# A change to a kernel

A Trainium2 kernel in raw Bass. Each change is traced through the code before it is run; then its result is given, and at the end why.

## The inputs

From the reference program:

~~~python
D_MODEL = 1024
BATCH = 1
SEQ = 256
DEPTH = 2
HEAD_DIM = 64
A_HEADS = 8
B_HEADS = 4
C_HEADS = 4
A_WIDTH = A_HEADS * HEAD_DIM
B_WIDTH = B_HEADS * HEAD_DIM
C_WIDTH = C_HEADS * HEAD_DIM
MIX_WIDTH = A_WIDTH + B_WIDTH + C_WIDTH
MOBA_BLOCK = 256
MOBA_TOPK = 3
MOBA_QCHUNK = 128
RET_CHUNK = 256
MLSTM_CHUNK = 128
PAD_MULT = 256
CONV_K = 4
RMS_EPS = 1e-6
HEAD_NORM_EPS = 1e-5
ROPE_BASE = 10000.0
SPLIT_SIZES = [A_WIDTH] * 4 + [B_WIDTH] * 4 + [C_WIDTH] * 5 + [C_HEADS, C_HEADS]
N_IN = sum(SPLIT_SIZES)
DEPTH_2 = 1
GRID_W = 64
D_MIX = D_MODEL
N_Q_HEADS = 8
N_KV_HEADS = 2
GQA_GROUP = N_Q_HEADS // N_KV_HEADS
ATTN_W = N_Q_HEADS * HEAD_DIM
KV_W = N_KV_HEADS * HEAD_DIM
LRU_W = D_MIX - ATTN_W
LRU_BLOCKS = 8
LRU_BW = LRU_W // LRU_BLOCKS
LRU_C = 8.0
CONV_W = 4
CONV_PAD_L = 2
ROPE_THETA = 10000.0
ROPE_HALF = HEAD_DIM // 2
Q_BLOCK = 128
N_EXPERTS = 32
TOP_K = 4
D_FF = D_MODEL
SWIGLU_ALPHA = 1.702
SWIGLU_LIMIT = 7.0
MOE_BLOCK = 256
NORM_EPS = 1e-5
def setup_inputs(seed=0):
    out = dict(first_inputs(seed))
    for name, value in second_inputs(seed + 1).items():
        if name != "x":
            out[name + "_2"] = value
    return out
def setup_inputs(seed=0):
    import zlib
    import numpy as np
    out = dict(_drawn_inputs(seed))
    spreads = {}
    factors = {'b_gate_2': 8.0, 'b_up_2': 24.172, 'b_down_2': 8.0}
    for name, (base, spread) in spreads.items():
        noise = np.random.default_rng([zlib.crc32(name.encode()), seed]).standard_normal(out[name].shape)
        drawn = base * np.exp(spread * noise) if base else spread * noise
        out[name] = __import__('jax').numpy.asarray(drawn.astype(out[name].dtype))
    for name, factor in factors.items():
        out[name] = (out[name] * factor).astype(out[name].dtype)
    return out
~~~

## The kernel

This version passes the check below. Parts that the changes do not touch are left out, as marked.

~~~python
from contextlib import ExitStack
import numpy as np
import concourse.bass as bass
from concourse import mybir
F32 = mybir.dt.float32
BF16 = mybir.dt.bfloat16
I32 = mybir.dt.int32
U32 = mybir.dt.uint32
ALU = mybir.AluOpType
ACT = mybir.ActivationFunctionType
AX = mybir.AxisListType.X
P = 128
D = 1024
S = 256
TC = S // P
KC = D // P
HD = 64
DEPTH = 2
# ... lines 19 to 21 left out
LRU = 512
LC = LRU // P
Q_HEADS, KV_HEADS = 8, 2
E = 32
TOPK = 4
T = 64
SLOTS = 6
SLOT = 4096
CAUSAL = 3 * P
LRU_C, SWIGLU_ALPHA, SWIGLU_LIMIT = 8.0, 1.702, 7.0
RMS_EPS, HEAD_EPS, NORM_EPS = 1e-6, 1e-5, 1e-5
SCALE = HD ** -0.5
# ... lines 34 to 40 stand in the diff
TR_L, PJ_L, SC_L = 16, 18, 27
ARG_L, RES_L, POW_L = 8, 11, 3
PJ_0, OUT_0 = 5, 1
STEPS_L = 106
MAIN_STEPS, PRE_STEPS, EX_STEPS = 6, 1, 8
# ... lines 46 to 54 stand in the diff
    t = {}
    t["ident"] = np.eye(P, dtype=f)
    t["ones"] = np.ones((P, P), f)
# ... lines 58 to 78 left out
    for name, fn in (("rope_cos", np.cos), ("rope_sin", np.sin)):
        cols = []
        for c in range(TC):
            tok = 128 * c + p
# ... lines 83 to 90 left out
    at, pos = {}, 0
    for k, v in t.items():
        at[k] = (pos, v.shape[1])
        pos += v.shape[1]
    return np.concatenate([v.astype(f) for v in t.values()], 1), at
def build(nc, ins, out):
    consts_at = ins["consts_at"]
    ctx = ExitStack()
    with ctx:
        def sb(name, shape, dt=F32):
            return ctx.enter_context(nc.sbuf_tensor(name, shape, dt))
        def sem(name):
            return ctx.enter_context(nc.semaphore(name))
        ring = sb("ring", [P, SLOTS, SLOT])
# ... lines 105 to 108 left out
        ident, ones = K("ident"), K("ones")
        x = sb("x", [P, TC, D])
        xn = sb("xn", [P, TC, D])
        hT = sb("hT", [P, KC, S])
        yT = hT
# ... lines 114 to 120 left out
        roww = sb("roww", [P, D])
        qkw = sb("qkw", [P, 2, HD])
        brout = sb("brout", [P, E])
        small = sb("small", [P, 256])
        wr = sb("wr", [P, KC, E])
        mem1 = sb("mem1", [P, 8 * S])
# ... lines 127 to 136 left out
        eB = sb("eB", [P, TC, 256])
# ... lines 138 to 155 left out
        xc, sq2 = four(mem3[:, 0:4 * S]), four(mem3[:, 4 * S:8 * S])
        flat2 = lambda a: a[:, :, :].rearrange("p c n -> p (c n)")
        gate = [[four(mem1[:, 0:4 * S]), four(mem1[:, 4 * S:8 * S])], [four(flat2(vA)), four(flat2(vgB))]]
        decay2 = [agT, eg]
        gel = four(xn_flat[:, 0:4 * S])
        lru_w = mem5[:, 0:2048].rearrange("p (u n) -> p u n", u=16)
        p2 = mem5[:, 0:2048].rearrange("p (h n) -> p h n", h=4)
        qk = mem4[:, 0:1280].rearrange("p (c h d) -> p c h d", c=TC, h=Q_HEADS + KV_HEADS)
        v2 = vC[:, :, :, :].rearrange("p c h d -> p (c h d)")[:, 0:2 * P].rearrange("p (c n) -> p c n", c=TC)
        rot1 = xn_flat[:, 1024:1664].rearrange("p (h d) -> p h d", d=HD)
        rot2 = mem2[:, 0:640].rearrange("p (h d) -> p h d", d=HD)
# ... lines 167 to 173 stand in the diff
        top_at = sb("top_at", [P, TC, 8], U32)
        n_more, n_before = sb("n_more", [P, E], I32), sb("n_before", [P, E], I32)
        at = [0]
# ... lines 177 to 181 left out
        logits, mask, expL, gates, half_gates = (piece(TC, E) for _ in range(5))
# ... lines 183 to 191 left out
        gT, gTx = mem5[:, 1024:1280], mem5[:, 1280:1536]
        sel = mem5[:, 1536:1664].rearrange("p (c n) -> p c n", c=TC)
        selg = mem5[:, 1664:1920].rearrange("p (c n) -> p c n", c=TC)
# ... lines 195 to 200 stand in the diff
        params_in, roww_in = sem("params_in"), sem("roww_in")
        w_in_slot = [sem(f"w_in_slot{i}") for i in range(SLOTS)]
        w_used = sem("w_used")
# ... lines 204 to 209 stand in the diff
        out_ready = sem("out_ready")
        act_arg, act_res = sem("act_arg"), sem("act_res")
        pow_arg, pow_res = sem("pow_arg"), sem("pow_res")
        probs_ready = sem("probs_ready")
        rows_ready = sem("rows_ready")
        qkC_ready, rotB_ready = sem("qkC_ready"), sem("rotB_ready")
        yC_ready, yB_ready, agT_done = sem("yC_ready"), sem("yB_ready"), sem("agT_done")
        fills = sem("fills")
        dve_step = sem("dve_step")
        ex_step = sem("ex_step")
        xc_ready, lru_w_in, lru_w_zero = sem("xc_ready"), sem("lru_w_in"), sem("lru_w_zero")
        qk_ready, lru_ready, y2_ready = sem("qk_ready"), sem("lru_ready"), sem("y2_ready")
        bias_zero, bias_in, bdown_in, wr_in = sem("bias_zero"), sem("bias_in"), sem("bdown_in"), sem("wr_in")
        mask_ready, gates_ready, count_ready = sem("mask_ready"), sem("gates_ready"), sem("count_ready")
        out_done = sem("out_done")
        ex = {n: sem("ex_" + n) for n in
              ("sel", "xs", "xs_out", "xt", "xt_out", "gu", "gc", "eg", "h", "ht", "ht_out", "y", "y_out",
               "selg", "gt", "gt_out", "o", "acc", "pe", "dve", "act", "bsel")}
        class Steps:
            def __init__(self, eng, s, base=0):
                self.eng, self.s, self.base, self.n = eng, s, base, 0
            def go(self, i):
                i.then_inc(self.s, 1)
                self.n += 1
            def wait(self):
                self.eng.wait_ge(self.s, self.base + self.n)
            def do(self, i):
                self.go(i)
                self.wait()
# ... lines 239 to 241 left out
        def _(sp):
# ... lines 243 to 250 left out
            def slot_free(turn, l):
# ... lines 252 to 255 left out
                else:
                    sp.wait_ge(pj_ready, l * PJ_L + [1, 3, 5, 0, 0, 1][turn])
                sp.sem_inc(load_begun, 1)
# ... lines 259 to 273 left out
            def load_expert(e, free):
                for turn, (name, h) in enumerate(EXPERT_LOADS):
                    free(turn)
                    src = ins[name][0, e, 512 * h:512 * h + 512, :]
                    load(turn, ring[:, turn, :], src.rearrange("a (p c) n -> p (a c n)", p=P))
            def free_of_block2(turn):
                if turn < 4:
                    sp.wait_ge(pj_ready, PJ_0 + DEPTH * PJ_L + [2, 4, 14, 16][turn])
                else:
                    sp.wait_ge(out_ready, OUT_0 + DEPTH + 1)
            load_expert(slice(0, 1), free_of_block2)
            with sp.Fori(0, E - 1) as e:
                def free_of_expert(turn):
                    sp.wait_ge(w_used, e * EXPERT_TURNS + (turn + 1))
                    sp.sem_inc(load_begun, 1)
                load_expert(bass.ds(e + 1, 1), free_of_expert)
            sp.wait_ge(x_ready, DEPTH + 5)
            sp.dma_start(out[0].rearrange("(c p) d -> p c d", p=P), xn[:, :, :]).then_inc(out_done, 16)
            sp.wait_ge(out_done, 16)
        @block.gpsimd
        def _(pool):
            def load(dst, src, s):
                pool.dma_start(dst, src).then_inc(s, 16)
            load(wr[:, :, :], ins["w_router_2"][0].rearrange("(k p) n -> p k n", p=P), wr_in)
            load(roww[:, :], ins["final_norm_w"].partition_broadcast(P), roww_in)
            pool.memset(vC[:, :, :, HD:HD + 1], 1.0).then_inc(fills, 1)
            minus_half = small[:, 224:256]
            pool.memset(minus_half, -0.5).then_inc(fills, 1)
            def power(n, count):
                pool.wait_ge(pow_arg, count)
                pool.tensor_tensor(small[:, 32:32 + n], small[:, 0:n], minus_half[:, 0:n], ALU.pow).then_inc(pow_res, 1)
# ... lines 305 to 307 left out
            pool.wait_ge(fills, 2)
            with pool.Fori(0, DEPTH) as l:
                for i, n in enumerate((2, 8, 8)):
                    power(n, l * POW_L + (i + 1))
            base_pow = DEPTH * POW_L
            pow_count = [base_pow]
# ... lines 314 to 334 stand in the diff
            load(bias[0:E, 0, :], ins["b_gate_2"][0], bias_in)
            load(bias[0:E, 1, :], ins["b_up_2"][0], bias_in)
            load(bdown[:, :], ins["b_down_2"][0], bdown_in)
            power2(2)
            pool.wait_ge(xn_ready, DEPTH + 2)
# ... lines 340 to 342 left out
        def _(act):
            A = nc.scalar.activation
            def load(dst, src, s, **kw):
                act.dma_start(dst, src, **kw).then_inc(s, 16)
            for l in range(DEPTH):
                r = N_ROWS1 * l
                load(rows[r:r + 8, :], ins["norm_w"][l].rearrange("(c p) -> c p", p=P), params_in)
                load(rows[r + 8:r + 24, :], ins["conv_w"][l].rearrange("t (c p) -> (t c) p", p=P), params_in)
                load(rows[r + 24:r + 28, :], ins["conv_b"][l].rearrange("(c p) -> c p", p=P), params_in)
# ... lines 352 to 358 stand in the diff
                 allow_slow_non_contiguous=True)
            load(hw_all[:, :, 0, :], ins["ret_norm_w"].partition_broadcast(P), params_in)
            load(hw_all[:, :, 1, :], ins["mlstm_norm_w"].partition_broadcast(P), params_in)
            load(qkw[:, 0, :], ins["q_norm_g_2"][0].partition_broadcast(P), params_in)
            load(qkw[:, 1, :], ins["k_norm_g_2"][0].partition_broadcast(P), params_in)
# ... lines 364 to 373 stand in the diff
                    act.wait_ge(pj_ready, l * PJ_L + (PJ_0 + u + 1))
                    return PJ[u % 4]
                def used(i):
                    i.then_inc(pj_used, 1)
                def arg(n):
                    act.wait_ge(act_arg, l * ARG_L + n)
                def result(i):
                    i.then_inc(act_res, 1)
                def softmax_exp(pair):
                    arg(5 + pair)
                    for h in (2 * pair, 2 * pair + 1):
                        for j, (a, b) in enumerate(((0, P), (P, CAUSAL))):
                            n = 2 * (h % 4) + j
# ... lines 387 to 393 stand in the diff
                    used(A(eC[:, c, 256:512], b[:, 0:256], ACT.Tanh, scale=0.5))
                for c in range(2):
# ... lines 396 to 439 left out
            def arg2():
                n_arg[0] += 1
                act.wait_ge(act_arg, n_arg[0])
            def unit2(u):
                act.wait_ge(pj_ready, DEPTH * PJ_L + PJ_0 + u + 1)
                return PJ[u % 4]
            def used2(i):
                i.then_inc(pj_used, 1)
            act.wait_ge(lru_w_zero, 1)
            for g, name in enumerate(("lru_wa_2", "lru_wi_2")):
                for d in range(2):
# ... lines 451 to 468 stand in the diff
                        b = unit2(4 + 4 * d + 2 * g + h)
                        for j in range(2):
                            c = 2 * h + j
# ... lines 472 to 492 stand in the diff
                    for c in range(TC):
                        n = 2 * j + c
                        i = A(p2[:, 2 * (pair % 2) + j, S * c:S * (c + 1)], SC[j][:, S * c:S * (c + 1)], ACT.Exp,
# ... lines 496 to 502 stand in the diff
            i.then_inc(act_res, 1)
            act.sem_inc(ex["y_out"], 1)
# ... lines 505 to 507 left out
            A(as_chunks(xs_sb), by_chunk(XS[:, :]), ACT.Copy).then_inc(ex["xs_out"], 1)
            act.wait_ge(count_ready, 2)
            with act.Fori(0, E) as e:
                first = act.value_load(n_before[0:1, bass.ds(e, 1)], min_val=0, max_val=16)
                more = act.value_load(n_more[0:1, bass.ds(e, 1)], min_val=0, max_val=3)
                with act.If(more > 0):
                    with act.Fori(0, more) as b:
# ... lines 515 to 518 left out
                        A(as_chunks(xs_sb), by_chunk(XS[:, :]), ACT.Copy).then_inc(ex["act"], 1)
                        dve_at(3)
                        A(tanh_g, g_sb, ACT.Tanh, scale=SWIGLU_ALPHA / 2).then_inc(ex["act"], 1)
                        pe_at(4)
                        A(hT_sb, HTB[:, :], ACT.Copy).then_inc(ex["act"], 1)
                        pe_at(5)
                        A(yx_sb, YB[:, :], ACT.Copy).then_inc(ex["act"], 1)
                act.wait_ge(ex["gc"], e + 1)
                A(tanh_g, g_sb, ACT.Tanh, scale=SWIGLU_ALPHA / 2).then_inc(ex["eg"], 1)
                act.wait_ge(ex["xs"], e + 2)
                A(as_chunks(xs_sb), by_chunk(XS[:, :]), ACT.Copy).then_inc(ex["xs_out"], 1)
                act.wait_ge(ex["ht"], e + 1)
                A(hT_sb, HTB[:, :], ACT.Copy).then_inc(ex["ht_out"], 1)
# ... lines 532 to 538 stand in the diff
            tp = nc.tensor.transpose
            def arrived(slot, n):
# ... lines 541 to 553 left out
            def causal_scores(b, stationary, moving, r):
                mm(b[:, 0:S], stationary[r:r + HD, 0:P], moving[r:r + HD, :], start=True, stop=True)
                return mm(b[:, S:CAUSAL], stationary[r:r + HD, P:S], moving[r:r + HD, P:S], start=True, stop=True,
                          skip_group_check=True)
            pe.sem_inc(pj_ready, PJ_0)
            pe.sem_inc(out_ready, OUT_0)
            pe.wait_ge(params_in, 16 * N_PARAM_LOADS)
            pe.wait_ge(ident_in, 16)
            tp(TR[1][:, 0:N_ROWS], rows[0:N_ROWS, :], ident[0:N_ROWS, 0:N_ROWS]).then_inc(tr_ready, 1)
            with pe.Fori(0, DEPTH) as l:
# ... lines 564 to 582 left out
                def a_scores(pair):
                    u = [6, 10, 12, 15][pair]
                    banks = [sc(u), sc(u + 1)]
# ... lines 586 to 672 left out
                for c in range(2):
                    b = sc(18 + c)
                    for j in range(2):
                        i = mm(b[:, S * j:S * (j + 1)], K("swap"), rawB[:, 2 * c + j, :], start=True, stop=True,
                               skip_group_check=True)
# ... lines 678 to 693 left out
                for c in range(TC):
                    for h in range(B_HEADS):
                        o = b[:, 256 * c + HD * h:256 * c + HD * (h + 1)]
                        lhs = [sB[:, h, 0:P]] if c == 0 else [sB[:, h, P:S], sB[:, h, S:CAUSAL]]
                        for s, w in enumerate(lhs):
                            i = mm(o, w, vgB[:, s, HD * h:HD * (h + 1)], start=(s == 0), stop=(s == len(lhs) - 1),
                                   skip_group_check=True)
# ... lines 701 to 710 left out
                pe.wait_ge(tr_used, l * TR_L + 14)
# ... lines 712 to 721 left out
                i.then_inc(tr_ready, 1)
                pe.wait_ge(tr_used, l * TR_L + 17)
                out_rows(4, yT[:, 0, :])
                out_rows(5, yT[:, 1, :], last=True).then_inc(out_ready, 1)
            tr_n = [1 + DEPTH * TR_L]
            def tr2():
                pe.wait_ge(tr_used, tr_n[0] - 1)
                tr_n[0] += 1
                return TR[tr_n[0] % 2]
            def pj2(u):
# ... lines 732 to 745 stand in the diff
                slot, n = g, IN2_GROUPS[g][1]
                arrived(slot, DEPTH * in_loads[slot] + 1)
                w = slot_cols(slot, n)
                for j in range(2):
# ... lines 750 to 758 stand in the diff
                b = pj2(4 + u)
                for j in range(2):
                    i = mm(b[:, S * j:S * (j + 1)], lru_w[:, 2 * u + j, :], xc[:, 2 * (u % 2) + j, :], start=True,
# ... lines 762 to 775 stand in the diff
                for n, ch in enumerate(chunks):
                    for c in range(TC):
                        i = tp(b[:, S * n + P * c:S * n + P * (c + 1)], qk[:, c, 2 * ch:2 * ch + 2, :], ident)
                i.then_inc(tr_ready, 1)
            pe.wait_ge(tr_used, tr_n[0])
            def scores2(pair):
                if pair:
                    pe.wait_ge(act_res, DEPTH * RES_L + 8 + pair)
                for c in range(TC):
                    for j in range(2):
                        r = HD * j
                        i = mm(SC[j][:, S * c:S * (c + 1)], qkT[r:r + HD, pair, P * c:P * (c + 1)], qkT[r:r + HD, 4, :],
                               start=True, stop=True, skip_group_check=True)
                        if c:
                            i.then_inc(sc_ready, 1)
            def turn2(pair):
                pe.wait_ge(probs_ready, DEPTH * 4 + pair + 1)
                for j in range(2):
# ... lines 794 to 798 left out
                    i.then_inc(tr_ready, 1)
            def out2(pair):
                pe.wait_ge(tr_used, tr_n[0])
                b = tr2()
                r = HD * (pair % 2)
                for j in range(2):
                    for kc in range(2):
                        i = mm(b[r:r + HD, S * j:S * (j + 1)], v2[:, kc, HD * j:HD * (j + 1)],
# ... lines 807 to 840 stand in the diff
                    i = mm(PJ[0][:, E * c:E * (c + 1)], hT[:, k, P * c:P * (c + 1)], wr[:, k, :],
                           start=(k == 0), stop=(k == KC - 1), skip_group_check=True)
            i.then_inc(out_ready, 1)
# ... lines 844 to 849 left out
            mm(PJ[1][:, 2 * E:3 * E], ones, mask[:, 1, :], start=False, stop=True, skip_group_check=True).then_inc(out_ready, 1)
# ... lines 851 to 854 left out
            i.then_inc(tr_ready, 1)
            pe.wait_ge(tr_used, tr_n[0])
# ... lines 857 to 877 left out
            def product(dst, slot, lhs, h, done):
                w = ring[:, slot, :].rearrange("p (c n) -> p c n", c=4)
                for c in range(4):
                    i = halves(lambda n, at: mm(dst[at, :], lhs[:, c, T * h:T * (h + 1)], w[:, c, 512 * n:512 * (n + 1)],
                                                start=(h == 0 and c == 0), stop=(done and h == 1 and c == 3),
                                                skip_group_check=True))
# ... lines 884 to 903 left out
            with pe.Fori(0, E) as e:
                first = pe.value_load(n_before[0:1, bass.ds(e, 1)], min_val=0, max_val=16)
# ... lines 906 to 967 left out
        def _(v):
            tt, ts, stt = v.tensor_tensor, v.tensor_scalar, v.scalar_tensor_tensor
            def bc(a, n):
                return a.unsqueeze(2).to_broadcast([a.shape[0], a.shape[1], n])
# ... lines 972 to 1193 left out
            res = Steps(v, act_res, DEPTH * RES_L)
            n_pow, n_tr = [DEPTH * POW_L], [1 + DEPTH * TR_L]
            def arg2(i):
                i.then_inc(act_arg, 1)
            def result2():
                res.n += 1
                res.wait()
            def powered(i):
                i.then_inc(pow_arg, 1)
                n_pow[0] += 1
                v.wait_ge(pow_res, n_pow[0])
            def tr2():
                n_tr[0] += 1
                v.wait_ge(tr_ready, n_tr[0])
                return TR[n_tr[0] % 2]
            def tr2_done(i):
                i.then_inc(tr_used, 1)
            def rstd(eps):
                powered(ts(small[:, 0:2], small[:, 64:66], 1.0 / D, eps, ALU.mult, ALU.add))
            def turned_tokens(scale):
                for u in range(4):
                    b = tr2()
                    if scale is None:
                        tr2_done(v.tensor_copy(hT[:, 2 * u:2 * u + 2, :], b[:, :].rearrange("p (c s) -> p c s", c=2)))
                    else:
# ... lines 1219 to 1240 stand in the diff
            st.do(tt(lam(4), lam(4), lam(5), ALU.add))
            st.go(tt(lam(3), lam(3), lam(1), ALU.mult))
            st.do(v.reciprocal(lam(4), lam(4)))
            st.go(tt(lam(3), lam(3), lam(4), ALU.mult))
# ... lines 1245 to 1258 stand in the diff
                    if j == 0:
                        i = ts(xc[:, c, :], lraw[:, c, 0:S], col("conv_w", c), col("conv_b", c), ALU.mult, ALU.add)
                    else:
# ... lines 1262 to 1264 left out
                if j < 3:
                    st.wait()
            v.wait_ge(xc_ready, 1)
            for d in range(2):
                v.wait_ge(pj_used, DEPTH * PJ_L + 8 + 4 * d)
                c8 = lam(5)[:, 4 * d:4 * d + 4].unsqueeze(2).to_broadcast([P, LC, S])
                arg2(stt(out=gate[d][0][:, :, :], in0=gate[d][0][:, :, :], scalar=1.0, in1=c8, op0=ALU.add, op1=ALU.mult))
                st.go(stt(out=gate[d][1][:, :, :], in0=gate[d][1][:, :, :], scalar=1.0, in1=xc[:, :, :], op0=ALU.add,
                          op1=ALU.mult))
# ... lines 1274 to 1306 stand in the diff
                st.do(v.tensor_reduce(small[:, 10 * c:10 * c + 10], rot1, AX, ALU.add))
            powered(ts(small[:, 0:20], small[:, 0:20], 1.0 / HD, 1e-6, ALU.mult, ALU.add))
            for c in range(TC):
# ... lines 1310 to 1315 left out
                st.wait()
# ... lines 1317 to 1324 left out
                st.wait()
# ... lines 1326 to 1332 left out
            def maxima2(pair):
                neg = neg2[:, 4 * (pair % 2):4 * (pair % 2) + 4]
                v.wait_ge(sc_ready, DEPTH * SC_L + 2 * pair + 2)
                for j in range(2):
                    st.go(v.tensor_reduce(neg[:, 2 * j:2 * j + 2], SC[j][:, :].rearrange("p (c k) -> p c k", c=2), AX, ALU.max))
                st.wait()
                arg2(ts(neg, neg, -SCALE, None, ALU.mult))
# ... lines 1340 to 1351 left out
            def out2(pair):
                b = tr2()
# ... lines 1354 to 1394 stand in the diff
            arg2(ts(negL.unsqueeze(2), top[:, :, 0:1], -1.0, None, ALU.mult))
            for c in range(TC):
                st.go(v.max_index(top_at[:, c, :], top[:, c, :], logits[:, c, :]))
            st.wait()
            st.do(v.tensor_copy(top_atf, top_at[:, :, :]))
            for k in range(TOPK):
                for c in range(TC):
                    at = top_atf[:, c, k:k + 1]
                    if k == 0:
                        i = ts(mask[:, c, :], K("iota32"), at, None, ALU.is_equal)
                    else:
                        i = stt(out=mask[:, c, :], in0=K("iota32"), scalar=at, in1=mask[:, c, :], op0=ALU.is_equal, op1=ALU.add)
# ... lines 1407 to 1412 stand in the diff
            st.do(v.tensor_reduce(rsum, gates, AX, ALU.add))
            st.do(v.reciprocal(rsum, rsum))
# ... lines 1415 to 1421 stand in the diff
            st.do(ts(place[:, :, 0:E], place[:, :, 0:E], -1.0, None, ALU.add))
            st.do(ts(nblk, PJ[1][:, 2 * E:3 * E], float(T), None, ALU.is_gt))
# ... lines 1424 to 1426 left out
            v.tensor_copy(n_more[:, :], nblk).then_inc(count_ready, 1)
            tt(n_before[:, :], ncum, nblk, ALU.subtract).then_inc(count_ready, 1)
# ... lines 1429 to 1435 stand in the diff
            iota = K("iota64")
            def select(at0, at1, ready):
                st2.go(ts(sel[:, 0, :], iota[:, 0:T], at0, None, ALU.is_equal))
                ts(sel[:, 1, :], iota[:, 0:T], at1, None, ALU.is_equal).then_inc(ready, 1)
# ... lines 1440 to 1443 left out
            def hidden(ready, gc_ready, tanh_ready):
# ... lines 1445 to 1449 left out
                stt(out=h_sb.rearrange("q (c p) -> q p c", c=4), in0=u_sb.rearrange("q (p c) -> q p c", c=4), scalar=1.0,
                    in1=g_sb.rearrange("q (p c) -> q p c", c=4), op0=ALU.add, op1=ALU.mult).then_inc(ready, 1)
            def add_sums(c, ready):
                for n in range(2):
                    i = tt(x[:, c, 512 * n:512 * (n + 1)], x[:, c, 512 * n:512 * (n + 1)], OB[n][:, :], ALU.add)
                    i.then_inc(ready, 1) if n else st2.go(i)
# ... lines 1456 to 1465 left out
            with v.Fori(0, E) as e:
                first = v.value_load(n_before[0:1, bass.ds(e, 1)], min_val=0, max_val=16)
# ... lines 1468 to 1546 left out
~~~

## The check

Each version is built for the chip and then run in the instruction-level simulator with its race detector on. The run must end, and the outputs must be finite and agree with the reference within bounds. A version can fail by a data race, a semaphore race, a deadlock, NaN or inf, wrong values, a read of memory that it has not written, or a refusal by the build. The simulator fills memory that was never written with NaN and refuses most reads of bytes that still belong to an earlier tile. The race detector takes semaphore waits and drains, with what follows from them, as order. Queue order serves between TensorE's matmuls and transposes, except in the row-tile case below; on another engine it does not order a compute instruction's write after an earlier compute instruction's read, whatever the distance. It also counts as data races, when nothing orders them, two engines on one PSUM bank and 32-partition quadrant, reads included; two matmuls from different row tiles of one tiling mode into one bank and quadrant; and two Pool instructions in which different Q7 cores both read or both write the same 16 partitions, the cores being counted from each operand's start partition. A wait on an engine's compute instruction covers its earlier compute instructions. Most reads of SBUF or PSUM bytes last written under another tensor's name are refused, padding included.

## Change 1, to the kernel above

~~~diff
--- before.py
+++ after.py
@@ -34,7 +34,7 @@
 IN_GROUPS = [(4096, 264), (3072, 512), (0, 512), (512, 512), (3584, 512),
              (1024, 512), (1536, 512), (2048, 512), (2560, 512)]
 LAYER_TURNS = 12
-IN2_GROUPS = [(768, 512), (1280, 512), (0, 512), (512, 256)]
+IN2_GROUPS = [(768, 512), (512, 256), (0, 512), (1280, 512)]
 BLOCK2_TURNS = 6
 EXPERT_LOADS = [("w_gate_2", 0), ("w_up_2", 0), ("w_gate_2", 1), ("w_up_2", 1), ("w_down_2", 0), ("w_down_2", 1)]
 EXPERT_TURNS = len(EXPERT_LOADS)
@@ -46,9 +46,9 @@
 N_ROWS1 = 28
 COL1 = {"norm": 0, "conv_w": 8, "conv_b": 24}
 COL2 = {k: DEPTH * N_ROWS1 + v for k, v in
-        {"norm1": 0, "conv_w": 8, "conv_b": 24, "ba": 28, "bi": 36, "lam": 44, "attn_g": 52, "lru_g": 56}.items()}
-N_ROWS = DEPTH * N_ROWS1 + 60
-N_PARAM_LOADS = 3 * DEPTH + 8 + 6
+        {"norm1": 0, "conv_w": 8, "conv_b": 24, "ba": 28, "bi": 36, "lam": 44, "attn_g": 52, "lru_g": 56, "norm2": 60}.items()}
+N_ROWS = DEPTH * N_ROWS1 + 68
+N_PARAM_LOADS = 3 * DEPTH + 9 + 6
 def shape_constants():
     f = np.float32
     p = np.arange(P)
@@ -167,7 +167,7 @@
         qkT = const[:, free_at:free_at + 5 * S].rearrange("p (c s) -> p c s", c=5)
         pT2 = const[:, free_at + 5 * S:free_at + 9 * S].rearrange("p (j n) -> p j n", j=2)
         ao = agT
-        mean2, half_row = eB[:, 0, :], eB[:, 1, :]
+        sqL, sqA = gate[1][1], sq2
         neg2, sum2, half_b = small[:, 80:88], small[:, 88:96], small[:, 192:208]
         def lam(i):
             return small[:, 136 + 8 * i:144 + 8 * i]
@@ -195,6 +195,7 @@
         bsel = mem5[:, 1920:1984]
         bank = [ctx.enter_context(nc.psum_tensor(f"bank{i}", [P, 512], F32)) for i in range(8)]
         PJ, TR, SC = bank[0:4], bank[4:6], bank[6:8]
+        LB = [bank[6], bank[7], bank[4], bank[5]]
         GB, UB, YB, XS, XTB, HTB, OB = bank[0], bank[1], bank[2], bank[3], bank[4], bank[5], bank[6:8]
         x_in, consts_in = sem("x_in"), sem("consts_in")
         ident_in = sem("ident_in")
@@ -204,6 +205,7 @@
         load_begun = sem("load_begun")
         x_ready = sem("x_ready")
         xn_ready = sem("xn_ready")
+        xw_ready = sem("xw_ready")
         tr_ready, tr_used = sem("tr_ready"), sem("tr_used")
         pj_ready, pj_used = sem("pj_ready"), sem("pj_used")
         sc_ready, sc_used = sem("sc_ready"), sem("sc_used")
@@ -314,21 +316,13 @@
             def power2(n):
                 pow_count[0] += 1
                 power(n, pow_count[0])
-            def wide_power():
-                pow_count[0] += 1
-                pool.wait_ge(pow_arg, pow_count[0])
-                pool.tensor_tensor(mean2, mean2, half_row, ALU.pow).then_inc(pow_res, 1)
             pool.wait_ge(sc_ready, DEPTH * SC_L)
             pool.memset(lru_w[:, :, :], 0.0).then_inc(lru_w_zero, 1)
-            power2(2)
+            power2(4)
             pool.wait_ge(x_ready, DEPTH + 2)
             load(roww[:, :], ins["norm2_g_2"][0].partition_broadcast(P), roww_in)
-            power2(2)
-            pool.memset(half_row, -0.5).then_inc(fills, 1)
-            pool.wait_ge(fills, 3)
-            wide_power()
             power2(20)
-            wide_power()
+            power2(4)
             pool.wait_ge(x_ready, DEPTH + 3)
             pool.memset(bias[:, :, :], 0.0).then_inc(bias_zero, 1)
             pool.wait_ge(bias_zero, 1)
@@ -352,7 +346,8 @@
             for name, key, pat in (("norm1_g_2", "norm1", "(c p) -> c p"), ("conv_w_2", "conv_w", "t (c p) -> (t c) p"),
                                    ("conv_b_2", "conv_b", "(c p) -> c p"), ("lru_ba_2", "ba", "d (c p) -> (d c) p"),
                                    ("lru_bi_2", "bi", "d (c p) -> (d c) p"), ("lru_lam_2", "lam", "d (c p) -> (d c) p"),
-                                   ("attn_out_g_2", "attn_g", "(c p) -> c p"), ("lru_out_g_2", "lru_g", "(c p) -> c p")):
+                                   ("attn_out_g_2", "attn_g", "(c p) -> c p"), ("lru_out_g_2", "lru_g", "(c p) -> c p"),
+                                   ("norm2_g_2", "norm2", "(c p) -> c p")):
                 src = ins[name][0].rearrange(pat, p=P)
                 load(rows[COL2[key]:COL2[key] + src.shape[0], :], src, params_in)
             load(gb_all[:, :, :], ins["gate_bias"].rearrange("l (g h) -> h l g", g=2), params_in,
@@ -364,10 +359,11 @@
             load(brout[:, :], ins["b_router_2"][0].partition_broadcast(P), params_in)
             act.wait_ge(x_in, 16)
             act.wait_ge(fills, 2)
-            def squares(ready, src=x):
-                act.wait_ge(x_ready, ready)
+            hT_rows = hT[:, :, :].rearrange("p (c k) s -> p c (k s)", c=TC)
+            def squares(s, ready, src, unread, at=64):
+                act.wait_ge(s, ready)
                 for c in range(TC):
-                    i = A(xn[:, c, :], src[:, c, :], ACT.Square, accum_out=small[:, 64 + c:65 + c])
+                    i = A(unread[:, c, :], src[:, c, :], ACT.Square, accum_out=small[:, at + c:at + 1 + c])
                 i.then_inc(act_res, 1)
             with act.Fori(0, DEPTH) as l:
                 def unit(u):
@@ -387,7 +383,7 @@
                             i = A(prob[:, h % 4, a:b], prob[:, h % 4, a:b], ACT.Exp, bias=small[:, 96 + n:97 + n],
                                   accum_out=small[:, 104 + n:105 + n])
                     result(i)
-                squares(l + 1)
+                squares(x_ready, l + 1, x, xn)
                 for c in range(TC):
                     b = unit(c)
                     A(cg[:, c, :], b[:, 0:264], ACT.Copy)
@@ -451,18 +447,19 @@
                     for j in range(2):
                         act.dma_start(lru_w[HD * j:HD * (j + 1), 8 * d + 4 * g:8 * d + 4 * g + 4, HD * j:HD * (j + 1)],
                                       ins[name][0, d].rearrange("(c j) i o -> j i c o", j=2)[j]).then_inc(lru_w_in, 16)
+            squares(x_ready, DEPTH + 1, x, hT_rows)
+            squares(xw_ready, 1, xn, mem1[:, :].rearrange("p (c d) -> p c d", c=TC), 66)
             arg2()
             A(lam(1), lam(0), ACT.Exp).then_inc(act_res, 1)
-            squares(DEPTH + 1)
             arg2()
             A(lam(3), lam(2), ACT.Ln).then_inc(act_res, 1)
-            squares(DEPTH + 2)
             for c in range(2):
                 b = unit2(c)
                 used2(A(lraw[:, 2 * c:2 * c + 2, 2:2 + S], b[:, :].rearrange("p (c s) -> p c s", c=2), ACT.Copy))
-            for c in range(2):
+            for c in range(TC):
                 b = unit2(2 + c)
-                used2(A(gel[:, 2 * c:2 * c + 2, :], b[:, :].rearrange("p (c s) -> p c s", c=2), ACT.Gelu_apprx_tanh))
+                A(qk[:, c, 8:10, :], b[:, 0:P].rearrange("p (g d) -> p g d", d=HD), ACT.Copy)
+                used2(A(v2[:, c, :], b[:, P:2 * P], ACT.Copy))
             for d in range(2):
                 for g in range(2):
                     for h in range(2):
@@ -472,21 +469,20 @@
                             i = A(gate[d][g][:, c, :], b[:, S * j:S * (j + 1)], ACT.Tanh, scale=0.5,
                                   bias=half_b[:, 8 * g + 4 * d + c:8 * g + 4 * d + c + 1])
                         used2(i)
-            for c in range(TC):
-                b = unit2(12 + c)
-                used2(A(qk[:, c, 0:8, :].rearrange("p (j g) d -> p g j d", g=2),
-                        b[:, :].rearrange("p (g j d) -> p g j d", g=2, d=HD), ACT.Copy))
-            for c in range(TC):
-                b = unit2(14 + c)
-                A(qk[:, c, 8:10, :], b[:, 0:P].rearrange("p (g d) -> p g d", d=HD), ACT.Copy)
-                used2(A(v2[:, c, :], b[:, P:2 * P], ACT.Copy))
             for d in range(2):
                 arg2()
                 A(decay2[d][:, :, :], gate[d][0][:, :, :], ACT.Exp)
                 A(gate[d][0][:, :, :], gate[d][0][:, :, :], ACT.Tanh).then_inc(act_res, 1)
+            for c in range(TC):
+                b = unit2(12 + c)
+                used2(A(qk[:, c, 0:8, :].rearrange("p (j g) d -> p g j d", g=2),
+                        b[:, :].rearrange("p (g j d) -> p g j d", g=2, d=HD), ACT.Copy))
             for d in range(2):
                 arg2()
-                A(gate[d][0][:, :, :], gate[d][0][:, :, :], ACT.Sqrt).then_inc(act_res, 1)
+                A(gate[d][0][:, :, :], gate[d][0][:, :, :], ACT.Sqrt, scale=-1.0).then_inc(act_res, 1)
+            for c in range(2):
+                b = unit2(14 + c)
+                used2(A(gel[:, 2 * c:2 * c + 2, :], b[:, :].rearrange("p (c s) -> p c s", c=2), ACT.Gelu_apprx_tanh))
             for pair in range(4):
                 arg2()
                 for j in range(2):
@@ -496,7 +492,10 @@
                               scale=SCALE, bias=neg2[:, 4 * (pair % 2) + n:4 * (pair % 2) + n + 1],
                               accum_out=sum2[:, 4 * (pair % 2) + n:4 * (pair % 2) + n + 1])
                 i.then_inc(act_res, 1)
-            squares(DEPTH + 3)
+            for dst, src in ((sqL, gate[0][0]), (sqA, ao)):
+                arg2()
+                A(dst[:, :, :], src[:, :, :], ACT.Square).then_inc(act_res, 1)
+            squares(x_ready, DEPTH + 3, x, xn)
             arg2()
             for c in range(TC):
                 i = A(expL[:, c, :], logits[:, c, :], ACT.Exp, bias=negL[:, c:c + 1])
@@ -532,7 +531,7 @@
                 act.wait_ge(w_used, e * EXPERT_TURNS + EXPERT_TURNS)
                 act.wait_ge(ex["o"], e * 2 + 2)
                 A(y_sb, YB[:, :], ACT.Copy).then_inc(ex["y_out"], 1)
-            squares(DEPTH + 4)
+            squares(x_ready, DEPTH + 4, x, hT_rows)
         @block.tensor
         def _(pe):
             mm = nc.tensor.matmul
@@ -732,14 +731,14 @@
                 if u >= 4:
                     pe.wait_ge(pj_used, DEPTH * PJ_L + u - 3)
                 return PJ[u % 4]
-            def turn_tokens(ready):
-                pe.wait_ge(xn_ready, ready)
+            def turn_tokens(s, ready, src):
+                pe.wait_ge(s, ready)
                 for u in range(4):
                     b = tr2()
                     for k in (2 * u, 2 * u + 1):
                         for c in range(TC):
                             o = S * (k - 2 * u) + P * c
-                            i = tp(b[:, o:o + P], xn[:, c, P * k:P * (k + 1)], ident)
+                            i = tp(b[:, o:o + P], src[:, c, P * k:P * (k + 1)], ident)
                     i.then_inc(tr_ready, 1)
                 pe.wait_ge(tr_used, tr_n[0])
             def group2(g, kind, u):
@@ -750,9 +749,9 @@
                     b = pj2(u + j)
                     i = project_T(b, w, 2 * j) if kind == "T" else project(b, w, j, n)
                     i.then_inc(pj_ready, 1)
-            turn_tokens(DEPTH + 1)
+            turn_tokens(xn_ready, DEPTH + 1, xn)
             group2(0, "T", 0)
-            group2(1, "T", 2)
+            group2(1, "tok", 2)
             pe.wait_ge(lru_w_in, 16 * 8)
             pe.wait_ge(xc_ready, 1)
             for u in range(8):
@@ -762,14 +761,7 @@
                            stop=True, skip_group_check=True)
                 i.then_inc(pj_ready, 1)
             group2(2, "tok", 12)
-            group2(3, "tok", 14)
-            def channel_sums(ready):
-                pe.wait_ge(y2_ready, ready)
-                b = tr2()
-                for c in range(LC):
-                    i = mm(b[:, 0:S], ones, sq2[:, c, :], start=(c == 0), stop=(c == LC - 1))
-                i.then_inc(tr_ready, 1)
-            channel_sums(1)
+            group2(3, "T", 14)
             pe.wait_ge(qk_ready, 1)
             for chunks in ((4,), (0, 1), (2, 3)):
                 b = tr2()
@@ -807,34 +799,47 @@
                                pT2[:, j, S * kc:S * (kc + 1)], start=(kc == 0), stop=(kc == 1), skip_group_check=True)
                 i.then_inc(tr_ready, 1)
             w = [slot_cols(4, 512), slot_cols(5, 512)]
-            def out_rows2(k, lhs, first=False, last=False):
-                for c in range(TC):
-                    for h in range(2):
-                        i = mm(PJ[2 * c + h][:, :], lhs[:, P * c:P * (c + 1)], w[h][:, k, :], start=first, stop=last)
+            def attn_rows(ks, first):
+                pe.wait_ge(y2_ready, 1 if first else 2)
+                for n, k in enumerate(ks):
+                    for c in range(TC):
+                        for h in range(2):
+                            i = mm(PJ[2 * c + h][:, :], yT[:, k, P * c:P * (c + 1)], w[h][:, k, :],
+                                   start=(first and n == 0), stop=(not first and n == 1))
                 return i
             scores2(0)
             scores2(1)
             turn2(0)
+            scores2(2)
             out2(0)
-            scores2(2)
             turn2(1)
+            scores2(3)
             out2(1)
-            scores2(3)
             turn2(2)
-            out2(2)
-            pe.wait_ge(lru_ready, 1)
             arrived(4, DEPTH * in_loads[4] + 1)
             arrived(5, DEPTH * in_loads[5] + 1)
-            for k in range(4, 8):
-                out_rows2(k, yT[:, k, :], first=(k == 4))
+            pe.wait_ge(pj_used, DEPTH * PJ_L + 16)
+            attn_rows((0, 2), True)
+            out2(2)
             turn2(3)
             out2(3)
-            channel_sums(2)
-            pe.wait_ge(y2_ready, 3)
-            for k in range(4):
-                i = out_rows2(k, yT[:, k, :], last=(k == 3))
-            i.then_inc(out_ready, 1)
-            turn_tokens(DEPTH + 2)
+            attn_rows((1, 3), False).then_inc(out_ready, 1)
+            pe.wait_ge(act_res, DEPTH * RES_L + 14)
+            b = tr2()
+            for s, sq in enumerate((sqA, sqL)):
+                for c in range(TC):
+                    for k in range(LC):
+                        i = mm(b[:, 2 * s + c:2 * s + c + 1], sq[:, k, P * c:P * (c + 1)], ones[:, 0:1], start=(k == 0),
+                               stop=(k == LC - 1), skip_group_check=True)
+            i.then_inc(tr_ready, 1)
+            pe.wait_ge(lru_ready, 1)
+            for n, (c, h) in enumerate(((0, 0), (0, 1), (1, 0), (1, 1))):
+                if n == 2:
+                    pe.wait_ge(tr_used, tr_n[0])
+                for k in range(4, 8):
+                    i = mm(LB[n][:, :], yT[:, k, P * c:P * (c + 1)], w[h][:, k, :], start=(k == 4), stop=(k == 7))
+                i.then_inc(out_ready, 1)
+            turn_tokens(x_ready, DEPTH + 3, x)
             pe.wait_ge(wr_in, 16)
             for c in range(TC):
                 for k in range(KC):
@@ -1219,22 +1224,35 @@
                         st.go(ts(hT[:, 2 * u, :], b[:, 0:S], scale(2 * u), None, ALU.mult))
                         tr2_done(ts(hT[:, 2 * u + 1, :], b[:, S:512], scale(2 * u + 1), None, ALU.mult))
             col = lambda key, i, n=1: cols_all[:, COL2[key] + i:COL2[key] + i + n]
-            st.go(ts(half_b, col("ba", 0, 16), 0.5, None, ALU.mult))
+            v.wait_ge(roww_in, 16)
+            for c in range(TC):
+                i = tt(xn[:, c, :], x[:, c, :], roww[:, :], ALU.mult)
+                i.then_inc(xw_ready, 1) if c else st.go(i)
             st.go(v.memset(lraw[:, :, 0:2], 0.0))
             st.go(v.memset(lraw[:, :, 2 + S:3 + S], 0.0))
-            st.do(ts(lam(0), col("lam", 0, 8), -1.0, None, ALU.mult))
-            arg2(tt(lam(0), lam(0), col("lam", 0, 8), ALU.min))
+            st.go(ts(half_b, col("ba", 0, 16), 0.5, None, ALU.mult))
+            st.go(ts(lam(0), col("lam", 0, 8), -1.0, None, ALU.mult))
             result2()
-            st.do(ts(lam(2), lam(1), 1.0, None, ALU.add))
+            st.do(ts(small[:, 0:2], small[:, 64:66], 1.0 / D, RMS_EPS, ALU.mult, ALU.add))
+            st.do(v.reciprocal(small[:, 2:4], small[:, 0:2]))
             result2()
-            rstd(RMS_EPS)
-            v.wait_ge(roww_in, 16)
+            st.do(tt(small[:, 2:4], small[:, 2:4], small[:, 66:68], ALU.mult))
+            powered(ts(small[:, 2:4], small[:, 2:4], 1.0 / D, NORM_EPS, ALU.mult, ALU.add))
+            st.do(tt(small[:, 68:70], small[:, 32:34], small[:, 34:36], ALU.mult))
+            for c in range(TC):
+                i = ts(xn[:, c, :], xn[:, c, :], small[:, 68 + c:69 + c], None, ALU.mult)
+                i.then_inc(xn_ready, 1) if c else st.go(i)
             for c in range(TC):
                 i = stt(out=x[:, c, :], in0=x[:, c, :], scalar=small[:, 32 + c:33 + c], in1=roww[:, :], op0=ALU.mult,
                         op1=ALU.mult)
                 i.then_inc(x_ready, 1) if c else st.go(i)
-            arg2(ts(lam(4), lam(2), -1.0, None, ALU.add))
+            st.wait()
+            turned_tokens(lambda k: col("norm1", k))
+            arg2(tt(lam(0), lam(0), col("lam", 0, 8), ALU.min))
+            result2()
+            arg2(ts(lam(2), lam(1), 1.0, None, ALU.add))
             v.wait_ge(act_arg, DEPTH * ARG_L + 2)
+            st.do(ts(lam(4), lam(2), -1.0, None, ALU.add))
             st.do(ts(lam(5), lam(4), 0.0, None, ALU.is_equal))
             result2()
             st.go(tt(lam(3), lam(3), lam(5), ALU.add))
@@ -1245,14 +1263,6 @@
             st.do(ts(lam(5), col("lam", 0, 8), -1.0, 0.0, ALU.mult, ALU.max))
             st.do(tt(lam(3), lam(3), lam(5), ALU.add))
             st.do(ts(lam(5), lam(3), -LRU_C / 2, None, ALU.mult))
-            result2()
-            rstd(NORM_EPS)
-            v.wait_ge(x_ready, DEPTH + 2)
-            for c in range(TC):
-                i = ts(xn[:, c, :], x[:, c, :], small[:, 32 + c:33 + c], None, ALU.mult)
-                i.then_inc(xn_ready, 1) if c else st.go(i)
-            st.wait()
-            turned_tokens(lambda k: col("norm1", k))
             v.wait_ge(pj_used, DEPTH * PJ_L + 2)
             for j in range(4):
                 for c in range(LC):
@@ -1274,33 +1284,24 @@
             for d in range(2):
                 t = gate[d][0][:, :, :]
                 result2()
-                st.do(ts(sq2[:, :, :], t, -1.0, 1.0, ALU.mult, ALU.add))
-                st.do(v.reciprocal(sq2[:, :, :], sq2[:, :, :]))
-                arg2(stt(out=t, in0=t, scalar=-2.0, in1=sq2[:, :, :], op0=ALU.mult, op1=ALU.mult))
+                st.do(tt(sq2[:, :, :], decay2[d][:, :, :], decay2[d][:, :, :], ALU.mult))
+                arg2(stt(out=t, in0=sq2[:, :, :], scalar=1.0, in1=t, op0=ALU.add, op1=ALU.mult))
                 v.wait_ge(act_arg, DEPTH * ARG_L + 5 + d)
-            for d in range(2):
-                result2()
+            wr_in_norm = wr[:, :, :]
+            v.wait_ge(wr_in, 16)
+            st.do(tt(wr_in_norm, wr_in_norm, bc(col("norm2", 0, KC), E), ALU.mult))
+            def recurrence(d):
                 st.do(stt(out=gate[d][1][:, :, :], in0=gate[d][1][:, :, :], scalar=0.5, in1=gate[d][0][:, :, :],
                           op0=ALU.mult, op1=ALU.mult))
+                way = (lambda a: a[:, ::-1]) if d else (lambda a: a)
                 for c in range(LC):
-                    way = (lambda a: a[:, ::-1]) if d else (lambda a: a)
                     st.go(v.tensor_tensor_scan(way(gate[d][0][:, c, :]), way(decay2[d][:, c, :]), way(gate[d][1][:, c, :]),
                                                0.0, ALU.mult, ALU.add))
-            st.wait()
-            lru = gate[0][0]
-            st.do(tt(lru[:, :, :], lru[:, :, :], gate[1][0][:, :, :], ALU.add))
-            st.do(tt(lru[:, :, :], lru[:, :, :], gel[:, :, :], ALU.mult))
-            tt(sq2[:, :, :], lru[:, :, :], lru[:, :, :], ALU.mult).then_inc(y2_ready, 1)
-            def channel_norm(src, key, first, ready):
-                b = tr2()
-                powered(ts(mean2, b[:, 0:S], 1.0 / LRU, NORM_EPS, ALU.mult, ALU.add))
-                v.sem_inc(tr_used, 1)
-                for c in range(LC):
-                    i = stt(out=yT[:, first + c, :], in0=src[:, c, :], scalar=col(key, c), in1=mean2, op0=ALU.mult,
-                            op1=ALU.mult)
-                    i.then_inc(ready, 1) if c == LC - 1 else st.go(i)
-            v.wait_ge(pj_used, DEPTH * PJ_L + 16)
-            channel_norm(lru, "lru_g", 4, lru_ready)
+            def weighted(src, key, chunks, first, ready):
+                for n, c in enumerate(chunks):
+                    i = ts(yT[:, first + c, :], src[:, c, :], col(key, c), None, ALU.mult)
+                    i.then_inc(ready, 1) if n == len(chunks) - 1 else st.go(i)
+            v.wait_ge(pj_used, DEPTH * PJ_L + 14)
             for c in range(TC):
                 f = qk[:, c, :, :]
                 st.do(tt(rot1, f, f, ALU.mult))
@@ -1354,41 +1355,63 @@
                 r, c = HD * (pair % 2), pair // 2
                 tr2_done(v.tensor_copy(ao[r:r + HD, c:c + 3:2, :], b[r:r + HD, :].rearrange("p (j s) -> p j s", j=2)))
             maxima2(0)
+            result2()
+            result2()
+            recurrence(0)
             normalise2(0)
             maxima2(1)
             turned2(0)
             normalise2(1)
+            maxima2(2)
             out2(0)
-            maxima2(2)
             turned2(1)
+            recurrence(1)
             normalise2(2)
+            maxima2(3)
             out2(1)
-            maxima2(3)
+            v.wait_ge(pj_used, DEPTH * PJ_L + 16)
+            v.wait_ge(tr_used, n_tr[0])
+            weighted(ao, "attn_g", (0, 2), 0, y2_ready)
             turned2(2)
             normalise2(3)
+            lru = gate[0][0]
+            st.wait()
+            st.do(tt(lru[:, :, :], lru[:, :, :], gate[1][0][:, :, :], ALU.add))
+            arg2(tt(lru[:, :, :], lru[:, :, :], gel[:, :, :], ALU.mult))
             out2(2)
             turned2(3)
-            out2(3)
-            v.wait_ge(tr_used, n_tr[0])
-            tt(sq2[:, :, :], ao[:, :, :], ao[:, :, :], ALU.mult).then_inc(y2_ready, 1)
-            channel_norm(ao, "attn_g", 0, y2_ready)
+            v.wait_ge(act_arg, DEPTH * ARG_L + 11)
+            weighted(lru, "lru_g", range(LC), 4, lru_ready)
+            b = tr2()
+            r, c = HD * (3 % 2), 3 // 2
+            arg2(v.tensor_copy(ao[r:r + HD, c:c + 3:2, :], b[r:r + HD, :].rearrange("p (j s) -> p j s", j=2)))
+            v.wait_ge(act_arg, DEPTH * ARG_L + 12)
+            v.sem_inc(tr_used, 1)
+            weighted(ao, "attn_g", (1, 3), 0, y2_ready)
+            b = tr2()
+            i = ts(small[:, 0:4], b[:, 0:4], 1.0 / LRU, NORM_EPS, ALU.mult, ALU.add)
+            powered(i)
+            v.sem_inc(tr_used, 1)
             v.wait_ge(out_ready, OUT_0 + DEPTH + 1)
-            for c in range(TC):
-                for h in range(2):
-                    i = tt(x[:, c, 512 * h:512 * (h + 1)], x[:, c, 512 * h:512 * (h + 1)], PJ[2 * c + h][:, :], ALU.add)
-                    i.then_inc(x_ready, 1) if c and h else st.go(i)
+            for banks, at, last in ((PJ, 32, False), (LB, 34, True)):
+                for n in range(4):
+                    c, h = n // 2, n % 2
+                    if last:
+                        v.wait_ge(out_ready, OUT_0 + DEPTH + 2 + n)
+                    part = x[:, c, 512 * h:512 * (h + 1)]
+                    i = stt(out=part, in0=banks[n][:, :], scalar=small[:, at + c:at + c + 1], in1=part, op0=ALU.mult,
+                            op1=ALU.add)
+                    i.then_inc(x_ready, 1) if last and n == 3 else st.go(i)
+                st.wait()
             v.wait_ge(x_ready, DEPTH + 3)
+            turned_tokens(None)
             result2()
             rstd(NORM_EPS)
-            v.wait_ge(roww_in, 32)
-            for c in range(TC):
-                i = stt(out=xn[:, c, :], in0=x[:, c, :], scalar=small[:, 32 + c:33 + c], in1=roww[:, :], op0=ALU.mult,
-                        op1=ALU.mult)
-                i.then_inc(xn_ready, 1) if c else st.go(i)
-            turned_tokens(None)
-            v.wait_ge(out_ready, OUT_0 + DEPTH + 2)
-            st.do(tt(logits, PJ[0][:, 0:2 * E].rearrange("p (c e) -> p c e", c=2),
-                     brout[:, :].unsqueeze(1).to_broadcast([P, TC, E]), ALU.add))
+            v.wait_ge(out_ready, OUT_0 + DEPTH + 6)
+            for c in range(TC):
+                st.go(stt(out=logits[:, c, :], in0=PJ[0][:, E * c:E * (c + 1)], scalar=small[:, 32 + c:33 + c],
+                          in1=brout[:, :], op0=ALU.mult, op1=ALU.add))
+            st.wait()
             for c in range(TC):
                 st.go(v.max(out=top[:, c, :], in_=logits[:, c, :]))
             st.wait()
@@ -1407,6 +1430,11 @@
                     i.then_inc(mask_ready, 1) if (k, c) == (TOPK - 1, TC - 1) else st.go(i)
                 if k < TOPK - 1:
                     st.wait()
+            v.wait_ge(roww_in, 32)
+            for c in range(TC):
+                i = stt(out=xn[:, c, :], in0=x[:, c, :], scalar=small[:, 32 + c:33 + c], in1=roww[:, :], op0=ALU.mult,
+                        op1=ALU.mult)
+                i.then_inc(xn_ready, 1) if c else st.go(i)
             result2()
             v.wait_ge(mask_ready, 1)
             st.do(tt(gates, expL, mask, ALU.mult))
@@ -1415,7 +1443,7 @@
             tt(gates, gates, bc(rsum, E), ALU.mult).then_inc(gates_ready, 1)
             v.wait_ge(gates_ready, 1)
             st.go(ts(half_gates, gates, 0.5, None, ALU.mult))
-            v.wait_ge(out_ready, OUT_0 + DEPTH + 3)
+            v.wait_ge(out_ready, OUT_0 + DEPTH + 7)
             st.go(v.memset(place[:, :, E:E + 1], -1.0))
             st.do(stt(out=place[:, :, 0:E], in0=PJ[1][:, 0:2 * E].rearrange("p (c e) -> p c e", c=2), scalar=1.0, in1=mask,
                       op0=ALU.add, op1=ALU.mult))
@@ -1429,7 +1457,7 @@
             v.sem_inc(gates_ready, 1)
             b = tr2()
             tr2_done(v.tensor_copy(gatesT, b[0:E, 0:S]))
-            v.wait_ge(out_ready, OUT_0 + DEPTH + 4)
+            v.wait_ge(out_ready, OUT_0 + DEPTH + 8)
             for c in range(TC):
                 for h in range(2):
                     st.go(tt(x[:, c, 512 * h:512 * (h + 1)], x[:, c, 512 * h:512 * (h + 1)], PJ[2 * c + h][:, :], ALU.add))
~~~

### Trace

1. The hunks, in order.
- `IN2_GROUPS` swaps the (1280,512) and (512,256) groups between turns 1 and 3. `norm2` adds 8 rows and one parameter load.
- `mean2` and `half_row` go; `sqL` = `gate[1][1]` and `sqA` = `sq2` come. `LB` is banks 6, 7, 4, 5. `xw_ready` is new.
- Pool: the wide powers go, and the order becomes 4, 20, 4, then 2.
- ACT: `squares` takes a semaphore, a destination and a column. The copies, `Gelu` and `Sqrt` are reordered, and two `Square` results are added.
- PE: regrouped projections, `attn_rows`, column sums, LRU rows into `LB`, and transposes of unnormalised `x`.
- DVE: new norm algebra, reordered recurrences, `weighted`, new final addition, router scaling, later `xn` write, and `out_ready` counts raised by 4.

2. Parameters. `N_ROWS` is 56 + 68 = 124, which fits 128 partitions and the TR[1] transpose. `N_PARAM_LOADS` gains 1 for one new load. `col("norm2", 0, KC)` reads 8 columns that this transpose fills. The counts agree.

3. Initial norm. ACT squares `x` into `hT_rows` with sums in `small[:, 64:66]` (result 1), then after `xw_ready` squares `xn` into mem1 with sums in 66:68 (result 2). DVE calls `result2()` before reading 64:66 and again before reading 66:68. Only then does it scale `xn` in place and overwrite `x`. Is hT still read by the last layer's PE rows? `x_ready` DEPTH+1 follows the addition of those products, so it is not. Power 4 fills `small[:, 32:36]`, as the two factors need.

4. Does `act_arg` agree on both sides? Offsets on DVE: min 1, `lam(2)` 2, gates 3 and 4, root arguments 5 and 6, `maxima2` 7 to 10, lru 11, ao 12, negL 13. ACT consumes Exp 1, Ln 2, decay 3 and 4, Sqrt 5 and 6, pairs 7 to 10, Squares 11 and 12, expL 13. The explicit waits `+2`, `+5 + d`, `+11` and `+12` name the same instructions.

5. Could PE and DVE block each other in attention? PE posts TR banks as turn 0, out 0, turn 1, out 1, turn 2, out 2, turn 3, out 3. DVE takes turned 0, out 0, turned 1, out 1, turned 2, out 2, turned 3, out 3. `scores2(3)` waits `act_res` +11, the Exp of pair 2; its argument comes from `maxima2(2)`, which DVE issues before `out2(0)`. `attn_rows((0, 2), True)` waits for `y2_ready` 1, which DVE posts after `out2(1)`. Pairs 0 and 1 fill ao chunks 0 and 2, and PE has already issued `out2(1)`. No cycle shows.

6. PSUM. The PJ banks start new sums only after `pj_used` +16, the last Gelu. LB[0] and LB[1] are the SC banks; PE has waited `act_res` +14, past all pair Exps. LB[2] and LB[3] are TR banks, entered at n = 2 after `pe.wait_ge(tr_used, tr_n[0])`. `turn_tokens(x_ready, DEPTH + 3, x)` reuses TR only after DVE has read LB. The four column sums in `b` close one after another, so a later `start` clears only bits of finished sums. Each final `stt` has one PSUM tensor input. These accesses are ordered and legal.

7. Now `act_res`, with offsets above DEPTH * RES_L. ACT increments: x squares 1, xw squares 2, Exp 3, Ln 4, decay 5 and 6, Sqrt 7 and 8, pairs 9 to 12, `sqL` 13, `sqA` 14, `squares(x_ready, DEPTH + 3, x, xn)` 15, expL 16.

8. The DVE side uses `res.n += 1` followed by `res.wait()`. The calls are: two in the initial norm (1, 2), after the min argument (3), after `is_equal` (4), the root loop (5, 6), the two before `recurrence(0)` (7, 8), and four for the `normalise2` pairs (9 to 12). The body of `normalise2` is left out. Still, the earlier version's printed calls give 8 before the pairs, and its `squares(DEPTH + 3)` is result 13, so the passing count needs one per pair.

9. Do the two added Squares get counted on DVE? In the changed DVE lines after `arg2(tt(lru...` there are `wait_ge(act_arg, ... + 11)` and `+ 12`, which are DVE's own increments, and `tr2()`. None of them changes `res.n`. PE waits `act_res` +14. So the `result2()` after `turned_tokens(None)` waits for 13, which is the `sqL` Square. It is already met, since the column sums that DVE has read were behind 14.

10. What follows that wait? `rstd(NORM_EPS)` does `ts(small[:, 0:2], small[:, 64:66], ...)`. Columns 64 and 65 are being written by ACT's accumulators in result 15. Does another chain order them? ACT starts on `x_ready` DEPTH+3. DVE then takes `tr_ready` through `turned_tokens(None)`, but PE transposes `x` after that same `x_ready`, with no wait on ACT. PE's +14 wait was earlier. So nothing orders the ACT write of `small[:, 64:66]` before the DVE read: a data race on every schedule, even where the Square happens to finish in time.

11. The lag continues. The next `result2()` waits for 14, while `expL` is result 16, yet `tt(gates, expL, mask, ALU.mult)` reads `expL`. Between them DVE writes `xn[:, c, :]`, which result 15's Square uses as its throwaway output, also without a wait on 15. These are further unordered pairs.

12. Remaining places. `wr` is scaled after `wr_in` 16, and PE reads it after the later `x_ready` chain. The second `roww` load waits `x_ready` DEPTH+2, after its last old reader; DVE waits `roww_in` 32 before the new read. `out_ready` gains four LB increments, matching +6, +7 and +8. `weighted` for the LRU half writes yT chunks 4 to 7 long after the projections read hT.

13. Weighing: argument, power, transpose and output counts line up, but two new ACT results have no matching step in DVE's result counter. The first effect is the unordered read of `small[:, 64:66]` in the second norm's `rstd`; stale sums could also give wrong values, but the detector should meet the race first. The residual doubt is the unseen body of `normalise2`. The forecast is a data race.

Verdict before the run: it fails with a data race (chance of passing: 4 in 100).

### Result

The version failed with a data race.

~~~text
RaceCondition: Single-core race (core 0)
READ(ring) without proper synchronization with prior op WRITE(ring) that updates w_in_slot4 to 96, but this READ only waited on w_in_slot4 >= 80. The prior op is SDMA packets on HWDGE queue of SP (qSPDynamicHW) engines 0,1,2,3,4,5,6,7,8,9,10,11,12,13,14,15 (#34 on engine 0).
Prior Instruction I-186 :  SP DMACopy wait:S[out_ready]>=4 out=[dt.float32@ring_set+16384:[[24576, 128], [1, 4096]]] in=[dt.float32@in_w_down_2_dram_set:[[4096, 128], [1, 4096]]] queue=qSPDynamicHW mode=Copy oob_is_err=True cce_op=AluOpType.bypass single_packet=False ant_dge_precooked=True  update:S[w_in_slot4]+=16
Current Instruction I-1601 :  PE Matmult wait:S[lru_ready]>=1 out=[dt.float32@bank6_set:[[512, 128], [1, 512]]] in=[dt.float32@ring_set+18432:[[24576, 128], [1, 512]], dt.float32@hT_set+1024:[[2048, 128], [1, 128]]] start_tensor_calc=True stop_tensor_calc=False tile_size=(128, 128) tile_position=(0, 0) 
~~~

## Trying a fix

The message's SP write, I-186, loads `w_down_2` into slot 4 (ring offset 16384) after `out_ready` >= 4, raising `w_in_slot4` to 96. PE's read, I-1601, is the first LRU product into bank6: offset 18432 is slot 4, k = 4, covered only to 80. `OUT_0 + DEPTH + 1` is 4, which the change now posts after `attn_rows((1, 3), False)`. The `LB` products still read slots 4 and 5 and post offsets 2 to 5. Thus `free_of_block2` must wait for `OUT_0 + DEPTH + 5`; one wait expression serves both slots, and DVE's counts stay. The same kind of stale count stands in DVE's result counter, as steps 9 to 11 found: the two added Squares are uncounted. Adding 2 before the second norm's `result2()` makes its waits 15 and then 16, given the likely one result per `normalise2`.

~~~diff
--- before.py
+++ after.py
@@ -283,5 +283,5 @@
                     sp.wait_ge(pj_ready, PJ_0 + DEPTH * PJ_L + [2, 4, 14, 16][turn])
                 else:
-                    sp.wait_ge(out_ready, OUT_0 + DEPTH + 1)
+                    sp.wait_ge(out_ready, OUT_0 + DEPTH + 5)
             load_expert(slice(0, 1), free_of_block2)
             with sp.Fori(0, E - 1) as e:
@@ -1406,4 +1406,5 @@
             v.wait_ge(x_ready, DEPTH + 3)
             turned_tokens(None)
+            res.n += 2
             result2()
             rstd(NORM_EPS)
~~~

Count 7 is posted by the last LRU product, so both slots' reads precede the expert loads. PE reaches it without needing those loads, so no cycle appears. DVE's waits become 15 for the Square sums and 16 for `expL`; ACT posts both from inputs DVE has already supplied. The risk is a result count in the unseen `normalise2` body, or a further fault among the reused buffers that the first race hid. The printed chains otherwise agree, so passing is likely. Chance of passing: 83 in 100.

The patched version passed the check.

The run confirms that the two hunks together suffice; the second was not tested alone and rests partly on the left-out body of `normalise2`, and the patched version was not run on a chip. The patch cures the fault. "Count 7" is false: `OUT_0 + DEPTH + 5` is 8. The "must" holds for slot 5; slot 4 needs only 7, so its load gives up overlap with the (1, 1) products.

## Why change 1 failed

A DMA write over bytes that are still to be read must be ordered after the last such read; the message reports a read and a write of slot 4 with no such order. Before the change, the single increment followed all output row products and protected both slots. The second norm's read needs a wait that covers ACT's sums. A chip could be harmed too: the architecture page of the Trainium skill calls unsynchronised concurrent access to the same memory a real hazard, and the products could use `w_down_2` data.

The trace in hindsight. The forecast was right, but by a wrong cause: steps 7 to 11 rest on the result counter, while the message names the ring. Step 13 is false where it expects the detector to meet the `small[:, 64:66]` race first. Its "output counts line up" fails at SP: step 12 matched only DVE's +6, +7 and +8 and never took up `free_of_block2`. The counter lag is a second fault by the code (waits for 13 and 14 where 15 and 16 are due); no run showed its failure. In the patched version `res.n += 2` restores 15 and 16. Step 8 rested on the left-out body of `normalise2`.

To carry over. When a change splits work and moves part of it after the semaphore increment that used to end it, check every waiter on that semaphore, the DMA queue's buffer-free waits included, against the last read of each ring slot. For added increments, recount the waiting engine's counter.
